# Re-pipelining of the kernel's tail (last two FFN output tiles, residual, PLE gate) with matching changes to pool mapping, SGU head timing and the weight queue

A Trainium2 kernel in Tile, reviewed for correctness before it was run.

## The reference

~~~python
import jax, jax.numpy as jnp
from jax import lax
import numpy as np
D_MODEL = 1024
BATCH = 1
SEQ = 512
DEPTH = 1
CHUNK = 64
PLE_DIM = 256
EPS = 1e-6
D_SGU = 1024
SGU_BLOCK = 128
SGU_HEADS = 8
SGU_HEAD_DIM = D_SGU // SGU_HEADS
D_CONV = 1024
CONV_WIDTH = 31
D_POOL = 1024
POOL_WINDOWS = (2, 4, 8, 16)
POOL_GROUPS = len(POOL_WINDOWS)
POOL_GROUP_DIM = D_POOL // POOL_GROUPS
N_BRANCH = 3
D_IN = 2 * D_SGU + 2 * D_CONV + D_POOL + N_BRANCH * D_MODEL
SPLITS = (2 * D_SGU, 2 * D_SGU + 2 * D_CONV, 2 * D_SGU + 2 * D_CONV + D_POOL)
D_FF = -(-8 * D_MODEL // (3 * 256)) * 256
kernel_name = "hybrid_sgu_conformer_pool_block"
def rms_norm(x, g):
    xf = x.astype(jnp.float32)
    y = xf * lax.rsqrt(jnp.mean(xf * xf, axis=-1, keepdims=True) + EPS)
    return (y * g.astype(jnp.float32)).astype(x.dtype)
def layer_norm(x, g, b):
    xf = x.astype(jnp.float32)
    mu = jnp.mean(xf, axis=-1, keepdims=True)
    xc = xf - mu
    var = jnp.mean(xc * xc, axis=-1, keepdims=True)
    y = xc * lax.rsqrt(var + EPS) * g.astype(jnp.float32) + b.astype(jnp.float32)
    return y.astype(x.dtype)
def sgu_mask():
    c = jnp.arange(SGU_BLOCK) // CHUNK
    return c[None, :] <= c[:, None]
def spatial_gating(z, w_s, b_s, g_v, b_v):
    u, v = jnp.split(z, 2, axis=-1)
    v = layer_norm(v, g_v, b_v)
    bsz, s, _ = v.shape
    nb = s // SGU_BLOCK
    v = v.reshape(bsz, nb, SGU_BLOCK, SGU_HEADS, SGU_HEAD_DIM)
    w = jnp.where(sgu_mask()[None], w_s, jnp.zeros_like(w_s))
    mixed = jnp.einsum('hij,bnjhc->bnihc', w, v) + b_s.T[None, None, :, :, None]
    return u * mixed.reshape(bsz, s, D_SGU)
def conformer_conv(z, w_dw, b_dw, g_ln, b_ln):
    a, gate = jnp.split(z, 2, axis=-1)
    h = a * jax.nn.sigmoid(gate)
    h = lax.conv_general_dilated(
        h, w_dw, window_strides=(1,), padding=((CONV_WIDTH - 1, 0),),
        dimension_numbers=('NWC', 'WIO', 'NWC'),
        feature_group_count=D_CONV) + b_dw
    h = layer_norm(h, g_ln, b_ln)
    return jax.nn.silu(h)
def multiscale_pool(z, w_pool, s_pool):
    bsz, s, _ = z.shape
    zf = z.astype(jnp.float32)
    cs = jnp.cumsum(zf, axis=1)
    t = jnp.arange(1, s + 1, dtype=jnp.float32)
    outs = []
    for gi, w in enumerate(POOL_WINDOWS):
        sl = slice(gi * POOL_GROUP_DIM, (gi + 1) * POOL_GROUP_DIM)
        c = cs[..., sl]
        prev = jnp.pad(c[:, :s - w], ((0, 0), (w, 0), (0, 0)))
        cnt = jnp.minimum(t, float(w))[None, :, None]
        outs.append((c - prev) / cnt - zf[..., sl])
    pooled = jnp.stack(outs, axis=2).astype(z.dtype)
    mixed = jnp.einsum('bsgc,gcd->bsgd', pooled, w_pool)
    return mixed.reshape(bsz, s, D_POOL) * s_pool
def setup_inputs(seed: int = 0) -> dict:
    key = jax.random.key(seed)
    ks = jax.random.split(key, 32)
    f32 = jnp.float32
    def nrm(k, shape, scale):
        return jax.random.normal(k, shape, f32) * scale
    def gain(k, shape):
        return 1.0 + 0.05 * jax.random.normal(k, shape, f32)
    L = DEPTH
    return {
        "x": nrm(ks[0], (BATCH, SEQ, D_MODEL), 1.0),
        "p": nrm(ks[1], (DEPTH, BATCH, SEQ, PLE_DIM), 1.0),
        "g_mix_pre": gain(ks[2], (L, D_MODEL)),
        "w_in": nrm(ks[3], (L, D_MODEL, D_IN), D_MODEL ** -0.5),
        "w_sgu_s": nrm(ks[4], (L, SGU_HEADS, SGU_BLOCK, SGU_BLOCK), SGU_BLOCK ** -0.5),
        "b_sgu_s": 1.0 + 0.1 * jax.random.normal(ks[5], (L, SGU_HEADS, SGU_BLOCK), f32),
        "g_sgu_v": gain(ks[6], (L, D_SGU)),
        "b_sgu_v": nrm(ks[7], (L, D_SGU), 0.02),
        "w_sgu_out": nrm(ks[8], (L, D_SGU, D_MODEL), D_SGU ** -0.5),
        "w_dw": nrm(ks[9], (L, CONV_WIDTH, 1, D_CONV), CONV_WIDTH ** -0.5),
        "b_dw": nrm(ks[10], (L, D_CONV), 0.02),
        "g_conv_ln": gain(ks[11], (L, D_CONV)),
        "b_conv_ln": nrm(ks[12], (L, D_CONV), 0.02),
        "w_conv_out": nrm(ks[13], (L, D_CONV, D_MODEL), D_CONV ** -0.5),
        "w_pool": nrm(ks[14], (L, POOL_GROUPS, POOL_GROUP_DIM, POOL_GROUP_DIM), POOL_GROUP_DIM ** -0.5),
        "s_pool": 1.0 + 0.1 * jax.random.normal(ks[15], (L, D_POOL), f32),
        "w_pool_out": nrm(ks[16], (L, D_POOL, D_MODEL), D_POOL ** -0.5),
        "w_out": nrm(ks[17], (L, D_MODEL, D_MODEL), D_MODEL ** -0.5),
        "g_mix_post": gain(ks[18], (L, D_MODEL)),
        "g_ffn_pre": gain(ks[19], (L, D_MODEL)),
        "w_ffn_in": nrm(ks[20], (L, D_MODEL, 2 * D_FF), D_MODEL ** -0.5),
        "w_ffn_out": nrm(ks[21], (L, D_FF, D_MODEL), D_FF ** -0.5),
        "g_ffn_post": gain(ks[22], (L, D_MODEL)),
        "w_ple": nrm(ks[23], (L, PLE_DIM, D_MODEL), PLE_DIM ** -0.5),
        "w_ple_gate": nrm(ks[24], (L, D_MODEL, D_MODEL), D_MODEL ** -0.5),
    }
def reference(x, p, g_mix_pre, w_in, w_sgu_s, b_sgu_s, g_sgu_v, b_sgu_v, w_sgu_out,
              w_dw, b_dw, g_conv_ln, b_conv_ln, w_conv_out, w_pool, s_pool, w_pool_out,
              w_out, g_mix_post, g_ffn_pre, w_ffn_in, w_ffn_out, g_ffn_post,
              w_ple, w_ple_gate):
    h = x
    bsz, s, _ = x.shape
    for i in range(DEPTH):
        hn = rms_norm(h, g_mix_pre[i])
        proj = hn @ w_in[i]
        z_sgu, z_conv, z_pool, z_gate = jnp.split(proj, SPLITS, axis=-1)
        br_a = spatial_gating(jax.nn.gelu(z_sgu), w_sgu_s[i], b_sgu_s[i],
                              g_sgu_v[i], b_sgu_v[i]) @ w_sgu_out[i]
        br_b = conformer_conv(z_conv, w_dw[i], b_dw[i],
                              g_conv_ln[i], b_conv_ln[i]) @ w_conv_out[i]
        br_c = multiscale_pool(z_pool, w_pool[i], s_pool[i]) @ w_pool_out[i]
        gates = jax.nn.sigmoid(z_gate).reshape(bsz, s, N_BRANCH, D_MODEL)
        merged = gates[:, :, 0] * br_a + gates[:, :, 1] * br_b + gates[:, :, 2] * br_c
        h = h + rms_norm(merged @ w_out[i], g_mix_post[i])
        hn = rms_norm(h, g_ffn_pre[i])
        f_gate, f_up = jnp.split(hn @ w_ffn_in[i], 2, axis=-1)
        f = (jax.nn.silu(f_gate) * f_up) @ w_ffn_out[i]
        h = h + rms_norm(f, g_ffn_post[i])
        h = h + jax.nn.sigmoid(h @ w_ple_gate[i]) * (p[i] @ w_ple[i])
    return h
_drawn_inputs = setup_inputs
def setup_inputs(seed=0):
    import zlib
    import numpy as np
    out = dict(_drawn_inputs(seed))
    spreads = {}
    factors = {'g_sgu_v': 3.367, 'b_sgu_v': 8.0, 'b_dw': 3.926, 'g_conv_ln': 2.706, 'b_conv_ln': 8.0}
    for name, (base, spread) in spreads.items():
        noise = np.random.default_rng([zlib.crc32(name.encode()), seed]).standard_normal(out[name].shape)
        drawn = base * np.exp(spread * noise) if base else spread * noise
        out[name] = __import__('jax').numpy.asarray(drawn.astype(out[name].dtype))
    for name, factor in factors.items():
        out[name] = (out[name] * factor).astype(out[name].dtype)
    return out
~~~

## The kernel before

This version passed the check below.

~~~python
from contextlib import ExitStack, contextmanager
import concourse.bass as bass
import concourse.tile as tile
from concourse import mybir
from concourse._compat import with_exitstack
from concourse.masks import make_identity
F32 = mybir.dt.float32
F32R = mybir.dt.float32r
BF16 = mybir.dt.bfloat16
I32 = mybir.dt.int32
AF = mybir.ActivationFunctionType
ALU = mybir.AluOpType
PSUM = bass.MemoryType.PSUM
P = 128
T = 512
H = 256
D = 1024
KT = D // P
NB = T // P
WIDTH = 31
DFF = 2816
FT = DFF // P
EPS = 1e-6
WINDOWS = (2, 4, 8, 16)
GROUPS = (0, 1, 2, 3)
RSQRT_SEED = 1597404670.0
RSQRT_C1, RSQRT_C2, RSQRT_S = 1.50821101, 0.50740908, 0.375 ** 0.2
HALVES = (slice(0, H), slice(H, T))
FULL = slice(0, T)
VECS = (
    "g_mix_pre", "b_dw", "g_conv_ln", "b_conv_ln", "s_pool",
    "g_mix_post", "g_ffn_pre", "g_ffn_post", "b_sgu_s",
)
N_VEC = len(VECS) * KT
N_RAW = 3
N_FIRST = 2 * N_RAW * P
N_WARM = 8
TAPS = (4, 3, 5, 3, 5)
TAPS_U = 4
STAT_K, STAT_H, STAT_F, PLE_STAT = 4, 7, 2, 2
AHEAD_OUT = (2, 2, 2, 2, 3, 4, 5, 7)
class InOrder:
    def __init__(self, tc):
        self.tc, self.on = tc, False
    def engine(self, engine):
        order = self
        class Engine:
            def __getattr__(self, name):
                op = getattr(engine, name)
                def call(*args, **kw):
                    inst = op(*args, **kw)
                    return order.tc.keep_in_program_order(inst) if order.on else inst
                return call
        return Engine()
    @contextmanager
    def __call__(self, on=True):
        was, self.on = self.on, on
        yield
        self.on = was
@with_exitstack
def hybrid_block(
    ctx: ExitStack,
    tc: tile.TileContext,
    xT, pT, vecs, gb_v, w_first, w_sgu, w_mix, w_pool, w_ffn_in, w_ffn_out, w_ple, w_ple_gate, out,
):
    nc = tc.nc
    order = InOrder(tc)
    dve, act_e, pe = order.engine(nc.vector), order.engine(nc.scalar), order.engine(nc.tensor)
    const = ctx.enter_context(tc.tile_pool(name="const", bufs=1))
    stream = ctx.enter_context(tc.tile_pool(name="stream", bufs=3))
    wide = ctx.enter_context(tc.tile_pool(name="wide", bufs=2))
    act = ctx.enter_context(tc.tile_pool(name="act", bufs=8))
    tmp = ctx.enter_context(tc.tile_pool(name="tmp", bufs=6))
    stat = ctx.enter_context(tc.tile_pool(name="stat", bufs=2))
    dram = ctx.enter_context(tc.tile_pool(name="dram", bufs=1, space=bass.MemoryType.DRAM))
    psum = ctx.enter_context(tc.tile_pool(name="psum", bufs=7, space=PSUM))
    def bank(name):
        return psum.tile([P, T], F32, tag="ps", name=name)
    def wide_tile(name):
        return wide.tile([P, KT, T], F32, tag="wide", name=name)
    def slot(tag, name, dt=F32R, shape=(2, T)):
        return act.tile([P, *shape], dt, tag=tag, name=name, bufs=6 if tag == "tm" else 8)
    def t2(name, n=T):
        return tmp.tile([P, n], F32, tag="t2", name=name)
    def row(name):
        return stat.tile([P, T], F32, tag="row", name=name)
    vec = const.tile([P, N_VEC + WIDTH * KT], F32, name="vec")
    x_all = wide_tile("x_all")
    first_all = wide.tile([P, KT * T], F32, tag="wide", name="first_all")
    first_raw = []
    def first_cuts(k):
        return ((0, 2 * P), (2 * P, N_FIRST)) if k == 0 else ((0, N_FIRST),)
    nc.scalar.dma_start(out=vec[:, :N_VEC], in_=vecs[:, :N_VEC])
    for k in range(KT):
        if k < 5:
            first_raw.append(first_all[:, k * N_FIRST:(k + 1) * N_FIRST])
        else:
            first_raw.append(stream.tile([P, D], F32, tag="raw", name="raw")[:, :N_FIRST])
        nc.sync.dma_start(out=x_all[:, k], in_=xT[:, k])
        for c0, c1 in first_cuts(k):
            nc.sync.dma_start(out=first_raw[k][:, c0:c1], in_=w_first[k][:, c0:c1])
    def col(name, k):
        i = VECS.index(name) * KT + k
        return vec[:, i:i + 1]
    def tap(k, j):
        i = N_VEC + k * WIDTH + j
        return vec[:, i:i + 1]
    mean_mat = const.tile([P, P], F32, name="mean_mat")
    dve.memset(mean_mat, 1.0 / D)
    warm = const.tile([P, 1], F32, name="warm")
    act_e.copy(warm, mean_mat[:, :1])
    warm_up = const.tile([P, T], BF16, name="warm_up")
    dve.memset(warm_up, 0.0)
    ps = psum.tile([P, T], F32, tag="pst", name="ps_warm", bufs=1)
    for _ in range(N_WARM):
        pe.matmul(ps, lhsT=warm_up[:, :P], rhs=warm_up, start=True, stop=True)
    ident = const.tile([P, P], F32, name="ident")
    make_identity(nc, ident)
    cnt_i = const.tile([P, WINDOWS[-1]], I32, name="cnt_i")
    nc.gpsimd.iota(cnt_i, pattern=[[1, WINDOWS[-1]]], base=1, channel_multiplier=0)
    rcnt = const.tile([P, WINDOWS[-1]], F32, name="rcnt")
    dve.tensor_copy(rcnt, cnt_i)
    dve.reciprocal(rcnt, rcnt)
    def split(hi, lo, src):
        act_e.copy(hi, src)
        dve.tensor_tensor(out=lo, in0=src, in1=hi, op=ALU.subtract)
    def split_scaled(hi, lo, src, scale):
        act_e.activation(out=hi, in_=src, func=AF.Copy, scale=scale)
        dve.scalar_tensor_tensor(out=lo, in0=src, scalar=scale, in1=hi,
                                       op0=ALU.mult, op1=ALU.subtract)
    class Weights:
        AHEAD = 2
        def __init__(self):
            self.todo, self.ready = [], []
        def add(self, src, tag=None):
            self.todo.append((src, tag))
        def _next(self):
            src, tag = self.todo.pop(0)
            n = src.shape[1]
            raw = stream.tile([P, D], F32, tag="raw", name="raw")
            nc.sync.dma_start(out=raw[:, :n], in_=src)
            if tag is None:
                hi = stream.tile([P, D], F32R, tag="hi", name="hi")
                lo = stream.tile([P, D], F32R, tag="lo", name="lo")
            else:
                hi = slot(tag, "w_hi", shape=(D,))
                lo = slot(tag, "w_lo", shape=(D,))
            split(hi[:, :n], lo[:, :n], raw[:, :n])
            self.ready.append((hi, lo))
        def ahead(self, n):
            while self.todo and len(self.ready) < n:
                self._next()
        def get(self, ahead=AHEAD):
            self.ahead(1)
            got = self.ready.pop(0)
            self.ahead(ahead)
            return got
    weights = Weights()
    def mm3(out, wh, wl, xh, xl, first, last):
        pe.matmul(out, lhsT=wh, rhs=xh, start=first, stop=False)
        pe.matmul(out, lhsT=wh, rhs=xl, start=False, stop=False)
        pe.matmul(out, lhsT=wl, rhs=xh, start=False, stop=last)
    def blk(w, k):
        return w[:, k * P:(k + 1) * P]
    def product(ps, w, acts, hs=FULL, k0=0, last=True):
        hi, lo = w
        for i, a in enumerate(acts):
            mm3(ps[:, hs], blk(hi, i), blk(lo, i), a[:, 0, hs], a[:, 1, hs],
                k0 + i == 0, last and i == len(acts) - 1)
    def product_k_outer(banks, blocks, acts, hs, ks=range(KT)):
        for k in ks:
            a = acts[k]
            for ps, (hi, lo) in zip(banks, blocks):
                mm3(ps[:, hs], blk(hi, k), blk(lo, k), a[:, 0, hs], a[:, 1, hs],
                    k == 0, k == len(acts) - 1)
    background = []
    def drain(n):
        for _ in range(min(n, len(background))):
            with order():
                background.pop(0)()
    def rsqrt(y, a, t):
        dve.tensor_scalar(out=y.bitcast(I32), in0=a.bitcast(I32), scalar1=-0.5,
                          scalar2=RSQRT_SEED, op0=ALU.mult, op1=ALU.add)
        dve.tensor_tensor(out=t, in0=y, in1=y, op=ALU.mult)
        dve.scalar_tensor_tensor(out=t, in0=t, scalar=-RSQRT_C2 * RSQRT_S, in1=a,
                                 op0=ALU.mult, op1=ALU.mult)
        dve.scalar_tensor_tensor(out=y, in0=t, scalar=RSQRT_C1 * RSQRT_S, in1=y,
                                 op0=ALU.add, op1=ALU.mult)
        dve.tensor_tensor(out=t, in0=y, in1=y, op=ALU.mult)
        dve.tensor_tensor(out=t, in0=t, in1=a, op=ALU.mult)
        dve.scalar_tensor_tensor(out=t, in0=t, scalar=-10.0 / 3.0 * RSQRT_S ** 2, in1=t,
                                 op0=ALU.add, op1=ALU.mult)
        dve.scalar_tensor_tensor(out=y, in0=t, scalar=5.0 * RSQRT_S ** 4, in1=y,
                                 op0=ALU.add, op1=ALU.mult)
    def channel_mean(sums):
        ps = psum.tile([P, T], F32, tag="pst", name="ps_stat", bufs=1)
        ps = ps[:, :sums.shape[1]]
        pe.matmul(ps, lhsT=mean_mat, rhs=sums, start=True, stop=True)
        return ps
    def inv_rms(sums, y):
        rsqrt(y, channel_mean(sums), t2("rs_t", sums.shape[1]))
    def square(src, name="sq"):
        sq = t2(name, src.shape[1])
        act_e.activation(out=sq, in_=src, func=AF.Square)
        return sq
    def add_square(sums, src, i, engine):
        if i == 0:
            act_e.activation(out=sums, in_=src, func=AF.Square)
        else:
            add_sq(sums, square(src), i, engine)
    def add_sq(sums, sq, i, engine):
        if i == 1:
            dve.scalar_tensor_tensor(out=sums, in0=sq, scalar=EPS * D / P, in1=sums,
                                     op0=ALU.add, op1=ALU.add)
        else:
            engine.tensor_tensor(out=sums, in0=sums, in1=sq, op=ALU.add)
    C_U, C_V, C_A, C_G, C_P, C_M = 0, 8, 16, 24, 32, 40
    S_SGU, S_CONV, S_POOL, S_OUT = 64, 72, 80, 88
    N_PAIR = 3
    def add_mix(*blocks):
        for b in blocks:
            weights.add(w_mix[b])
    for k in range(N_RAW, KT):
        add_mix(C_A + k, C_G + k)
    add_mix(*range(C_V, C_V + 8))
    weights.add(w_sgu, "tm")
    add_mix(*range(C_U, C_U + 8))
    SGU_LAG = 4
    for n in range(KT + SGU_LAG):
        if n < KT:
            add_mix(C_M + n)
        if n >= SGU_LAG:
            add_mix(S_SGU + n - SGU_LAG)
    for g in GROUPS:
        add_mix(C_P + 2 * g, C_P + 2 * g + 1)
        if g != GROUPS[0]:
            weights.add(w_pool[g - 1])
    POOL_LAG = 3
    for n in range(KT + POOL_LAG):
        if n < KT:
            add_mix(C_M + 16 + n)
        if n == POOL_LAG - 1:
            weights.add(w_pool[GROUPS[-1]])
        if n >= POOL_LAG:
            add_mix(S_POOL + n - POOL_LAG)
    add_mix(*range(C_M + 8, C_M + 16))
    add_mix(*range(S_CONV, S_CONV + KT))
    add_mix(*range(S_OUT, S_OUT + KT))
    for src in (pT, w_ple[0], w_ple[1]):
        weights.add(src, "tm")
    for b in range(2 * FT):
        weights.add(w_ffn_in[b], "br" if b < 4 else None)
    ffn_out_cuts = ((0, 8), (8, 15), (15, 22))
    N_LAST = 4
    def add_out(n, c):
        c0, c1 = ffn_out_cuts[c]
        weights.add(w_ffn_out[n][:, c0 * P:c1 * P])
    for n in range(KT - 2):
        for c in range(3):
            add_out(n, c)
    for n, c in ((KT - 2, 0), (KT - 1, 0), (KT - 2, 1), (KT - 2, 2)):
        add_out(n, c)
    add_out(KT - 1, 1)
    add_out(KT - 1, 2)
    for n in range(KT):
        weights.add(w_ple_gate[n], "hn" if n == 0 else "tm" if 2 <= n < 4 else None)
    xg = [slot("br", f"xg{k}") for k in range(KT)]
    x_sums = row("x_sums")
    first = []
    for k in range(KT):
        split_scaled(xg[k][:, 0], xg[k][:, 1], x_all[:, k], col("g_mix_pre", k))
        if k < 7:
            pair = [slot("cv" if k < 4 else "tm", "first", shape=(D,)) for _ in range(2)]
        else:
            pair = [stream.tile([P, D], F32R, tag=t, name=t) for t in ("hi", "lo")]
        first.append([w[:, :N_FIRST] for w in pair])
        for c0, c1 in first_cuts(k):
            split(first[k][0][:, c0:c1], first[k][1][:, c0:c1], first_raw[k][:, c0:c1])
    for k in range(KT):
        add_square(x_sums, x_all[:, k], k, nc.gpsimd)
    weights.ahead(2)
    nc.sync.dma_start(out=vec[:, N_VEC:], in_=vecs[:, N_VEC:])
    h_conv = [slot("cv", f"h_conv{i}", F32) for i in range(4)]
    acc = [slot("cv", f"acc{i}", F32) for i in range(4)]
    def h_of(k):
        return h_conv[k // 2][:, k % 2, :]
    def acc_of(k):
        return acc[k // 2][:, k % 2, :]
    def conv_first(k):
        dve.tensor_scalar(out=acc_of(k), in0=h_of(k), scalar1=tap(k, WIDTH - 1),
                                    scalar2=col("b_dw", k), op0=ALU.mult, op1=ALU.add)
    def conv_tap(k, s):
        dve.scalar_tensor_tensor(
            out=acc_of(k)[:, s:], in0=h_of(k)[:, :T - s], scalar=tap(k, WIDTH - 1 - s),
            in1=acc_of(k)[:, s:], op0=ALU.mult, op1=ALU.add)
    def conv_add(k):
        if k == 1:
            nc.gpsimd.tensor_tensor(out=conv_sum, in0=acc_of(0), in1=acc_of(1), op=ALU.add)
        elif k > 1:
            nc.gpsimd.tensor_tensor(out=conv_sum, in0=conv_sum, in1=acc_of(k), op=ALU.add)
    def queue_conv(k):
        background.append(lambda: conv_first(k))
        for s in range(1, WIDTH):
            background.append(lambda s=s: conv_tap(k, s))
        background.append(lambda: conv_add(k))
    def glu(k, ps_a, ps_g, scale=None):
        sig = t2("sig")
        src = ps_g
        if scale is not None:
            dve.tensor_tensor(out=sig, in0=ps_g, in1=scale, op=ALU.mult)
            src = sig
        act_e.activation(out=sig, in_=src, func=AF.Sigmoid)
        if scale is not None:
            dve.tensor_tensor(out=sig, in0=sig, in1=scale, op=ALU.mult)
        dve.tensor_tensor(out=h_of(k), in0=ps_a, in1=sig, op=ALU.mult)
        queue_conv(k)
    hn = [slot("hn", f"hn{k}") for k in range(KT)]
    x_inv = row("x_inv")
    conv_sum = row("conv_sum")
    banks = [bank("ps_first") for _ in range(2 * N_RAW)]
    for k in range(KT):
        if k == STAT_K:
            inv_rms(x_sums, x_inv)
        for i, (w, a) in enumerate(((0, 0), (1, 0), (0, 1))):
            for j, ps in enumerate(banks):
                pe.matmul(ps, lhsT=blk(first[k][w], j), rhs=xg[k][:, a],
                                 start=k == 0 and i == 0, stop=k == KT - 1 and i == 2)
    for i in range(KT):
        t = t2("nrm")
        dve.scalar_tensor_tensor(out=t, in0=x_all[:, i], scalar=col("g_mix_pre", i),
                                       in1=x_inv, op0=ALU.mult, op1=ALU.mult)
        split(hn[i][:, 0], hn[i][:, 1], t)
    for k in range(N_RAW):
        glu(k, banks[2 * k], banks[2 * k + 1], x_inv)
    for k in range(N_RAW, KT):
        pair = []
        for _ in range(2):
            ps = bank("ps_ag")
            product(ps, weights.get(), hn)
            pair.append(ps)
            drain(TAPS[0])
        glu(k, *pair)
    def natural(dst, evacuate, taps):
        for c in range(2):
            banks = [bank("ps_nat") for _ in range(NB)]
            for kk in range(4):
                hi, lo = weights.get()
                for b in range(NB):
                    ts = slice(b * P, (b + 1) * P)
                    for j in range(2):
                        k = 2 * kk + j
                        a = hn[k]
                        ws = slice(j * T, (j + 1) * T)
                        pe.matmul(banks[b], lhsT=a[:, 0, ts], rhs=hi[:, ws],
                                         start=k == 0, stop=False)
                        pe.matmul(banks[b], lhsT=a[:, 1, ts], rhs=hi[:, ws],
                                         start=False, stop=False)
                        pe.matmul(banks[b], lhsT=a[:, 0, ts], rhs=lo[:, ws],
                                         start=False, stop=k == KT - 1)
                drain(taps)
                if kk == 3:
                    for b in range(NB):
                        evacuate(dst, b, c, banks[b])
                yield c, kk
    def blocks_of(t):
        return t.rearrange("p a b -> p (a b)").rearrange("p (n c) -> p n c", n=NB)
    v_all = blocks_of(wide_tile("v_all"))
    v_stats = const.tile([P, NB, 2, 6], F32, name="v_stats")
    def v_gelu(dst, b, c, ps):
        cs = slice(c * T, (c + 1) * T)
        act_e.activation(out=dst[:, b, cs], in_=ps, func=AF.Gelu_apprx_tanh)
        dve.bn_stats(out=v_stats[:, b, c, :], in_=dst[:, b, cs])
    g_bc = slot("tm", "g_bc", F32, (D,))
    nc.sync.dma_start(out=g_bc, in_=gb_v[0:1, :].broadcast_to([P, D]))
    b_bc = slot("tm", "b_bc", F32, (D,))
    nc.sync.dma_start(out=b_bc, in_=gb_v[1:2, :].broadcast_to([P, D]))
    for _ in natural(v_all, v_gelu, TAPS[1]):
        pass
    mv = const.tile([P, NB, 2], F32, name="v_mv")
    for b in range(NB):
        dve.bn_aggr(out=mv[:, b, :], in_=v_stats[:, b])
    v_a = const.tile([P, NB], F32, name="v_a")
    v_y = const.tile([P, NB], F32, name="v_y")
    v_t = const.tile([P, NB], F32, name="v_t")
    dve.tensor_scalar(out=v_a, in0=mv[:, :, 1], scalar1=EPS, scalar2=None, op0=ALU.add)
    rsqrt(v_y, v_a, v_t)
    def v_norm(b):
        dve.tensor_scalar(out=v_all[:, b], in0=v_all[:, b], scalar1=mv[:, b, 0:1],
                                scalar2=v_y[:, b:b + 1], op0=ALU.subtract, op1=ALU.mult)
    def v_gain(b):
        dve.tensor_tensor(out=v_all[:, b], in0=v_all[:, b], in1=g_bc, op=ALU.mult)
        nc.gpsimd.tensor_tensor(out=v_all[:, b], in0=v_all[:, b], in1=b_bc, op=ALU.add)
    background[:0] = [lambda f=f, b=b: f(b) for b in range(NB) for f in (v_norm, v_gain)]
    sg_hi, sg_lo = weights.get()
    for w in (sg_hi, sg_lo):
        masked = w.rearrange("p (h i) -> p h i", h=KT)
        dve.memset(masked[64:128, :, 0:64].bitcast(F32), 0.0)
    u_all = blocks_of(wide_tile("u_all"))
    def u_gelu(dst, b, c, ps):
        act_e.activation(out=dst[:, b, c * T:(c + 1) * T], in_=ps, func=AF.Gelu_apprx_tanh)
    sgu_T = [None] * KT
    gated = [None] * KT
    def mix_head(h):
        cs = slice(h * P, (h + 1) * P)
        vs = slot("tm", "v_split", shape=(2, NB, P))
        split(vs[:, 0], vs[:, 1], v_all[:, :, cs])
        ps = bank("ps_mix")
        mm3(ps, sg_hi[:, cs], sg_lo[:, cs], vs[:, 0], vs[:, 1], True, True)
        gated[h] = t2("gated")
        dve.scalar_tensor_tensor(
            out=gated[h].rearrange("p (n c) -> p n c", n=NB), in0=ps.rearrange("p (n c) -> p n c", n=NB),
            scalar=col("b_sgu_s", h), in1=u_all[:, :, cs], op0=ALU.add, op1=ALU.mult)
    def turn_head(h):
        pt = bank("ps_tr")
        for b in range(NB):
            bs = slice(b * P, (b + 1) * P)
            pe.transpose(out=pt[:, bs], in_=gated[h][:, bs], identity=ident)
        sgu_T[h] = slot("br", f"sgu{h}")
        split(sgu_T[h][:, 0], sgu_T[h][:, 1], pt)
    for c, kk in natural(u_all, u_gelu, TAPS_U):
        if c == 1:
            if kk:
                turn_head(kk - 1)
            mix_head(kk)
    merged = wide_tile("merged")
    def gate_tile(dst, taps):
        ps = bank("ps_gate")
        product(ps, weights.get(), hn)
        act_e.activation(out=dst, in_=ps, func=AF.Sigmoid)
        drain(taps)
    def branch_tile(acts, taps):
        ps = bank("ps_br")
        product(ps, weights.get(), acts)
        drain(taps)
        return ps
    for n in range(KT + SGU_LAG):
        if n < KT:
            gate_tile(merged[:, n, :], TAPS[2])
        if n < SGU_LAG:
            for h in ((3,), (4,), (5, 6), (7,))[n]:
                turn_head(h)
            for h in ((4,), (5, 6), (7,), ())[n]:
                mix_head(h)
        else:
            i = n - SGU_LAG
            ps = branch_tile(sgu_T, TAPS[2])
            dve.tensor_tensor(out=merged[:, i, :], in0=ps, in1=merged[:, i, :], op=ALU.mult)
    z_all = wide_tile("z_all")
    pool_T = [None] * KT
    pooled = [None] * 4
    def pool_windows(gi):
        w = WINDOWS[gi]
        z = z_all[:, 2 * gi:2 * gi + 2, :]
        cur, d = z, 1
        while d < w:
            nxt = slot("tm", "win", F32)
            nc.gpsimd.tensor_tensor(out=nxt[:, :, d:], in0=cur[:, :, d:], in1=cur[:, :, :T - d], op=ALU.add)
            nc.gpsimd.tensor_copy(nxt[:, :, :d], cur[:, :, :d])
            cur, d = nxt, 2 * d
        head = rcnt[:, None, :w].broadcast_to([P, 2, w])
        dve.tensor_tensor(out=cur[:, :, :w], in0=cur[:, :, :w], in1=head, op=ALU.mult)
        dve.tensor_tensor(out=cur[:, :, :w], in0=cur[:, :, :w], in1=z[:, :, :w], op=ALU.subtract)
        dve.scalar_tensor_tensor(out=cur[:, :, w:], in0=cur[:, :, w:], scalar=1.0 / w,
                                       in1=z[:, :, w:], op0=ALU.mult, op1=ALU.subtract)
        hi = slot("tm", "pl_hi")
        lo = slot("tm", "pl_lo")
        split(hi, lo, cur)
        pooled[gi] = hi, lo
    def pool_map(gi):
        wh, wl = weights.get()
        hi, lo = pooled[gi]
        for j in range(2):
            n = 2 * gi + j
            ps = bank("ps_pool")
            for k in range(2):
                s = slice(k * 256 + j * P, k * 256 + (j + 1) * P)
                mm3(ps, wh[:, s], wl[:, s], hi[:, k], lo[:, k], k == 0, k == 1)
            pool_T[n] = slot("br", f"pool{n}")
            split_scaled(pool_T[n][:, 0], pool_T[n][:, 1], ps, col("s_pool", n))
    for g in GROUPS:
        for n in (2 * g, 2 * g + 1):
            ps = bank("ps_z")
            product(ps, weights.get(), hn)
            act_e.copy(z_all[:, n, :], ps)
            drain(TAPS[3])
        pool_windows(g)
        if g != GROUPS[0]:
            pool_map(g - 1)
    gates = []
    for n in range(KT + POOL_LAG):
        if n < KT:
            gates.append(t2("gate"))
            gate_tile(gates[n], TAPS[4])
        if n == POOL_LAG - 1:
            pool_map(GROUPS[-1])
        if n >= POOL_LAG:
            i = n - POOL_LAG
            ps = branch_tile(pool_T, TAPS[4])
            t = t2("br")
            dve.tensor_tensor(out=t, in0=ps, in1=gates[i], op=ALU.mult)
            nc.gpsimd.tensor_tensor(out=merged[:, i, :], in0=merged[:, i, :], in1=t, op=ALU.add)
    drain(len(background))
    ps_mu = channel_mean(conv_sum)
    var_sum = row("var_sum")
    conv_inv = row("conv_inv")
    conv_T = [slot("br", f"conv{k}") for k in range(KT)]
    def ln_center(k):
        dve.tensor_tensor(out=acc_of(k), in0=acc_of(k), in1=ps_mu, op=ALU.subtract)
        add_square(var_sum, acc_of(k), k, nc.gpsimd)
    def ln_out(k):
        a = acc_of(k)
        dve.tensor_tensor(out=a, in0=a, in1=conv_inv, op=ALU.mult)
        act_e.activation(out=a, in_=a, func=AF.Silu, scale=col("g_conv_ln", k), bias=col("b_conv_ln", k))
        split(conv_T[k][:, 0], conv_T[k][:, 1], a)
    for k in range(KT):
        ln_center(k)
    inv_rms(var_sum, conv_inv)
    for k in range(KT):
        ln_out(k)
    gate_b = wide_tile("gate_b")
    for n in range(KT):
        gate_tile(gate_b[:, n, :], 0)
    mix_T = [slot("hn", f"mix{k}") for k in range(KT)]
    for n in range(KT):
        ps = branch_tile(conv_T, 0)
        t = t2("br")
        dve.tensor_tensor(out=t, in0=ps, in1=gate_b[:, n, :], op=ALU.mult)
        dve.tensor_tensor(out=t, in0=t, in1=merged[:, n, :], op=ALU.add)
        split(mix_T[n][:, 0], mix_T[n][:, 1], t)
    o_all = wide_tile("o_all")
    h_all = wide_tile("h_all")
    for k in range(0, KT, 2):
        nc.sync.dma_start(out=h_all[:, k:k + 2], in_=xT[:, k:k + 2])
    class Residual:
        def __init__(self, o, hs, y, dst, scale):
            self.o, self.hs, self.y, self.dst, self.scale = o, hs, y, dst, scale
            self.low = None
        def tile(self, k):
            hs, d, s, h = self.hs, self.dst[k], self.scale(k), h_all[:, k, self.hs]
            t = self.o[:, k, hs]
            dve.tensor_tensor(out=t, in0=t, in1=self.y, op=ALU.mult)
            self.flush()
            dve.tensor_tensor(out=h, in0=h, in1=t, op=ALU.add)
            act_e.activation(out=d[:, 0, hs], in_=h, func=AF.Copy, scale=s)
            self.low = lambda: dve.scalar_tensor_tensor(
                out=d[:, 1, hs], in0=h, scalar=s, in1=d[:, 0, hs], op0=ALU.mult, op1=ALU.subtract)
        def flush(self):
            if self.low:
                self.low()
            self.low = None
    hg = [slot("cv", f"hg{k}") for k in range(KT)]
    o_sums = row("o_sums")
    h_sums = row("h_sums")
    h_inv = row("h_inv")
    def mix_tile(n, w, hs):
        ps = bank("ps_o")
        product(ps, w, mix_T, hs)
        act_e.activation(out=o_all[:, n, hs], in_=ps[:, hs], func=AF.Copy, scale=col("g_mix_post", n))
        if n == 0:
            act_e.activation(out=o_sums[:, hs], in_=ps[:, hs], func=AF.Square)
            return None
        return square(ps[:, hs], "o_sq")
    def add_mixed(sq, n, hs):
        if n:
            add_sq(o_sums[:, hs], sq, n, dve)
    def ffn_gain(k):
        return col("g_ffn_pre", k)
    def square_h(k, hs):
        sq = o_all[:, k, hs] if k else h_sums[:, hs]
        act_e.activation(out=sq, in_=h_all[:, k, hs], func=AF.Square)
    def add_h(k, hs, engine):
        if k:
            add_sq(h_sums[:, hs], o_all[:, k, hs], k, engine)
    ple_dram = dram.tile([P, KT, T], F32, name="ple_dram")
    def ple_tile(n, w, p):
        ps = bank("ps_ple")
        for k in range(2):
            s = slice((2 * (n % 4) + k) * P, (2 * (n % 4) + k + 1) * P)
            ts = slice(k * T, (k + 1) * T)
            mm3(ps, w[0][:, s], w[1][:, s], p[0][:, ts], p[1][:, ts], k == 0, k == 1)
        t = t2("ple_out")
        act_e.copy(t, ps)
        nc.sync.dma_start(out=ple_dram[:, n], in_=t)
    with order():
        for n in range(KT):
            sq = mix_tile(n, weights.get(2), FULL)
            add_mixed(sq, n, FULL)
            weights.ahead(AHEAD_OUT[n])
        p_w, *w_ple_hl = [weights.get(0) for _ in range(3)]
        for n in range(KT):
            if n == PLE_STAT:
                y = t2("o_inv")
                inv_rms(o_sums, y)
                res = Residual(o_all, FULL, y, hg, ffn_gain)
            ple_tile(n, w_ple_hl[n // 4], p_w)
        blocks = [weights.get(0) for _ in range(2 * N_PAIR)]
        for k in range(KT):
            res.tile(k)
            if k > 1:
                add_h(k - 2, FULL, dve)
            if k:
                square_h(k - 1, FULL)
        res.flush()
        square_h(KT - 1, FULL)
        add_h(KT - 2, FULL, dve)
        add_h(KT - 1, FULL, dve)
        banks = [bank("ps_f") for _ in range(2 * N_PAIR)]
        product_k_outer(banks, blocks, hg, FULL, range(STAT_H))
        weights.ahead(2)
        inv_rms(h_sums, h_inv)
        product_k_outer(banks, blocks, hg, FULL, range(STAT_H, KT))
    f_T = []
    def swiglu(ps_g, ps_u):
        i = len(f_T)
        g = t2("silu")
        dve.tensor_tensor(out=g, in0=ps_g, in1=h_inv, op=ALU.mult)
        act_e.activation(out=g, in_=g, func=AF.Silu)
        f = t2("f")
        dve.tensor_tensor(out=f, in0=ps_u, in1=h_inv, op=ALU.mult)
        dve.tensor_tensor(out=f, in0=f, in1=g, op=ALU.mult)
        d = slot("hn" if i < 8 else "br" if i < 16 else "tm", f"f{i}")
        f_T.append(d)
        split(d[:, 0], d[:, 1], f)
    def ffn_tile(ahead=2):
        ps = bank("ps_f")
        product(ps, weights.get(ahead), hg)
        return ps
    with order():
        pair = [ffn_tile(0)]
        swiglu(banks[0], banks[1])
        pair.append(ffn_tile(1))
        swiglu(banks[2], banks[3])
        weights.ahead(2)
        swiglu(banks[4], banks[5])
        swiglu(*pair)
    for i in range(N_PAIR + 1, FT):
        swiglu(ffn_tile(), ffn_tile())
    o2_all = wide_tile("o2_all")
    h2 = [slot("cv", f"h2_{k}") for k in range(KT)]
    f_sums = row("f_sums")
    def evacuate(ps, n, hs):
        act_e.activation(out=o2_all[:, n, hs], in_=ps[:, hs], func=AF.Copy, scale=col("g_ffn_post", n))
        add_square(f_sums[:, hs], ps[:, hs], n, dve)
    def ffn_out(ps, n, c, w, hs=FULL):
        c0, c1 = ffn_out_cuts[c]
        product(ps, w, f_T[c0:c1], hs, c0, c1 == FT)
    for n in range(KT - 2):
        ps = bank("ps_fo")
        for c in range(3):
            ffn_out(ps, n, c, weights.get())
        evacuate(ps, n, FULL)
    ple = [slot("br", f"ple{i}", F32) for i in range(4)]
    for i in range(4):
        nc.sync.dma_start(out=ple[i], in_=ple_dram[:, 2 * i:2 * i + 2])
    lo_half, hi_half = HALVES
    def residual_ffn(hs):
        y = t2("f_inv", H)
        inv_rms(f_sums[:, hs], y)
        return Residual(o2_all, hs, y, h2, lambda k: 1.0)
    def finish(ps, n, hs):
        g = t2("pg", hs.stop - hs.start)
        act_e.activation(out=g, in_=ps[:, hs], func=AF.Sigmoid)
        dve.tensor_tensor(out=g, in0=g, in1=ple[n // 2][:, n % 2, hs], op=ALU.mult)
        dve.tensor_tensor(out=g, in0=g, in1=h_all[:, n, hs], op=ALU.add)
        nc.sync.dma_start(out=out[:, n, hs], in_=g)
    with order():
        ps = bank("ps_fo")
        halves = [bank("ps_fo") for _ in HALVES]
        ffn_out(ps, KT - 2, 0, weights.get(2))
        w = weights.get(1)
        for b, hs in zip(halves, HALVES):
            ffn_out(b, KT - 1, 0, w, hs)
        w = weights.get(1)
        ffn_out(ps, KT - 2, 1, w)
        weights.ahead(3)
        w = weights.get(2)
        ffn_out(ps, KT - 2, 2, w)
        weights.ahead(2)
        evacuate(ps, KT - 2, FULL)
        last = [weights.get(0), weights.get(0)]
        weights.ahead(2)
        for c in (1, 2):
            ffn_out(halves[0], KT - 1, c, last[c - 1], lo_half)
        evacuate(halves[0], KT - 1, lo_half)
        c0, c1 = ffn_out_cuts[1]
        hi, lo = last[0]
        product(halves[1], (hi, lo), f_T[c0:c0 + 3], hi_half, c0, False)
        res = residual_ffn(lo_half)
        product(halves[1], (hi[:, 3 * P:], lo[:, 3 * P:]), f_T[c0 + 3:c1], hi_half, c0 + 3, False)
        for k in range(KT):
            res.tile(k)
        res.flush()
        ffn_out(halves[1], KT - 1, 2, last[1], hi_half)
        evacuate(halves[1], KT - 1, hi_half)
        blocks = [weights.get(0) for _ in range(N_LAST)]
        banks = [bank("ps_pg") for _ in range(N_LAST)]
        product_k_outer(banks, blocks, h2, lo_half, range(STAT_F))
        res = residual_ffn(hi_half)
        for k in range(KT):
            res.tile(k)
        res.flush()
        product_k_outer(banks, blocks, h2, lo_half, range(STAT_F, KT))
        product_k_outer(banks, blocks, h2, hi_half)
        weights.ahead(2)
        for n in range(N_LAST):
            finish(banks[n], n, FULL)
        for n in range(N_LAST, KT):
            w = weights.get()
            for hs in ((FULL,) if n < KT - 1 else HALVES):
                ps = bank("ps_pg")
                product(ps, w, h2, hs)
                finish(ps, n, hs)
def _blocks(w):
    k, n = w.shape
    return w.reshape(k // P, P, n // P, P).transpose(2, 1, 0, 3).reshape(n // P, P, k)
def _wide_blocks(w):
    return w.reshape(4, 2, P, 2, T).transpose(3, 0, 2, 1, 4).reshape(8, P, D)
def _arrays(x, p, g_mix_pre, w_in, w_sgu_s, b_sgu_s, g_sgu_v, b_sgu_v, w_sgu_out, w_dw, b_dw,
            g_conv_ln, b_conv_ln, w_conv_out, w_pool, s_pool, w_pool_out, w_out, g_mix_post,
            g_ffn_pre, w_ffn_in, w_ffn_out, g_ffn_post, w_ple, w_ple_gate):
    import numpy as np
    def per_channel(a):
        return a.reshape(KT, P).T
    named = {
        "g_mix_pre": g_mix_pre, "b_dw": b_dw, "g_conv_ln": g_conv_ln, "b_conv_ln": b_conv_ln,
        "s_pool": s_pool, "g_mix_post": g_mix_post, "g_ffn_pre": g_ffn_pre,
        "g_ffn_post": g_ffn_post, "b_sgu_s": b_sgu_s,
    }
    taps = w_dw[0, :, 0, :].reshape(WIDTH, KT, P).transpose(2, 1, 0).reshape(P, KT * WIDTH)
    w_in = w_in[0]
    both = w_ffn_in[0].reshape(D, 2, FT, P).transpose(0, 2, 1, 3).reshape(D, 2 * DFF)
    return {
        "xT": x[0].T.reshape(KT, P, T).transpose(1, 0, 2),
        "pT": p[0, 0].T.reshape(2, P, T).transpose(1, 0, 2).reshape(P, 2 * T),
        "vecs": np.concatenate([per_channel(named[n][0]) for n in VECS] + [taps], axis=1),
        "gb_v": np.concatenate([g_sgu_v, b_sgu_v], axis=0),
        "w_first": w_in[:, 2 * D:4 * D].reshape(KT, P, 2, KT, P)[:, :, :, :N_RAW]
        .transpose(0, 1, 3, 2, 4).reshape(KT, P, N_FIRST),
        "w_sgu": w_sgu_s[0].transpose(2, 0, 1).reshape(P, D),
        "w_mix": np.concatenate(
            [_wide_blocks(w_in[:, :D]), _wide_blocks(w_in[:, D:2 * D]), _blocks(w_in[:, 2 * D:])]
            + [_blocks(w[0]) for w in (w_sgu_out, w_conv_out, w_pool_out, w_out)], axis=0),
        "w_pool": w_pool[0].reshape(4, 2, P, 256).transpose(0, 2, 1, 3).reshape(4, P, 512),
        "w_ffn_in": _blocks(both),
        "w_ffn_out": _blocks(w_ffn_out[0]),
        "w_ple": w_ple[0].reshape(2, P, 2, 4, P).transpose(2, 1, 3, 0, 4).reshape(2, P, D),
        "w_ple_gate": _blocks(w_ple_gate[0]),
    }
def kernel(**inputs):
    import numpy as np
    import concourse.bacc as bacc
    from concourse.bass_utils import run_bass_kernel_spmd
    nc = bacc.Bacc("TRN2", target_bir_lowering=False, num_devices=1)
    arrays, args = {}, {}
    for name, a in _arrays(**inputs).items():
        a = np.ascontiguousarray(a)
        arrays[f"in_{name}"] = a
        args[name] = nc.dram_tensor(f"in_{name}", a.shape, mybir.dt.from_np(a.dtype), kind="ExternalInput").ap()
    args["out"] = nc.dram_tensor("out_dram", (P, KT, T), F32, kind="ExternalOutput").ap()
    with tile.TileContext(nc, schedule_with_timeline_sim=True) as tc:
        hybrid_block(tc, **args)
    r = run_bass_kernel_spmd(nc, [arrays], core_ids=[0])
    got = np.asarray(r.results[0]["out_dram"])
    return np.ascontiguousarray(got.transpose(1, 0, 2).reshape(D, T).T).reshape(1, T, D)
~~~

## The change

The change aims to keep TensorE busy where the kernel used to wait for statistics and PSUM evacuation. Output tile `KT - 2` is finished in two token halves, and two more PLE-gate blocks (`N_MORE`) are computed while the second half's residual is prepared. Four gate weights are staged in the freed `hn` slots, and the PLE tiles are loaded later. Earlier in the kernel, the third pool map runs in the middle of the first pool gate, and the SGU transposes of heads 0 to 3 trail their heads by one more step.

~~~diff
--- before.py
+++ after.py
@@ -155,19 +155,19 @@
             got = self.ready.pop(0)
             self.ahead(ahead)
             return got
     weights = Weights()
-    def mm3(out, wh, wl, xh, xl, first, last):
-        pe.matmul(out, lhsT=wh, rhs=xh, start=first, stop=False)
-        pe.matmul(out, lhsT=wh, rhs=xl, start=False, stop=False)
-        pe.matmul(out, lhsT=wl, rhs=xh, start=False, stop=last)
+    def mm3(out, wh, wl, xh, xl, first, last, **kw):
+        pe.matmul(out, lhsT=wh, rhs=xh, start=first, stop=False, **kw)
+        pe.matmul(out, lhsT=wh, rhs=xl, start=False, stop=False, **kw)
+        pe.matmul(out, lhsT=wl, rhs=xh, start=False, stop=last, **kw)
     def blk(w, k):
         return w[:, k * P:(k + 1) * P]
-    def product(ps, w, acts, hs=FULL, k0=0, last=True):
+    def product(ps, w, acts, hs=FULL, k0=0, last=True, **kw):
         hi, lo = w
         for i, a in enumerate(acts):
             mm3(ps[:, hs], blk(hi, i), blk(lo, i), a[:, 0, hs], a[:, 1, hs],
-                k0 + i == 0, last and i == len(acts) - 1)
+                k0 + i == 0, last and i == len(acts) - 1, **kw)
     def product_k_outer(banks, blocks, acts, hs, ks=range(KT)):
         for k in ks:
             a = acts[k]
             for ps, (hi, lo) in zip(banks, blocks):
@@ -232,14 +232,16 @@
         if n >= SGU_LAG:
             add_mix(S_SGU + n - SGU_LAG)
     for g in GROUPS:
         add_mix(C_P + 2 * g, C_P + 2 * g + 1)
-        if g != GROUPS[0]:
+        if 0 < g < GROUPS[-1]:
             weights.add(w_pool[g - 1])
     POOL_LAG = 3
     for n in range(KT + POOL_LAG):
         if n < KT:
             add_mix(C_M + 16 + n)
+        if n == 0:
+            weights.add(w_pool[GROUPS[-2]])
         if n == POOL_LAG - 1:
             weights.add(w_pool[GROUPS[-1]])
         if n >= POOL_LAG:
             add_mix(S_POOL + n - POOL_LAG)
@@ -250,21 +252,21 @@
         weights.add(src, "tm")
     for b in range(2 * FT):
         weights.add(w_ffn_in[b], "br" if b < 4 else None)
     ffn_out_cuts = ((0, 8), (8, 15), (15, 22))
-    N_LAST = 4
+    N_LAST, N_MORE = 4, 2
     def add_out(n, c):
         c0, c1 = ffn_out_cuts[c]
         weights.add(w_ffn_out[n][:, c0 * P:c1 * P])
     for n in range(KT - 2):
         for c in range(3):
             add_out(n, c)
-    for n, c in ((KT - 2, 0), (KT - 1, 0), (KT - 2, 1), (KT - 2, 2)):
+    for n, c in ((KT - 2, 0), (KT - 1, 0), (KT - 2, 1), (KT - 2, 2), (KT - 1, 1)):
         add_out(n, c)
-    add_out(KT - 1, 1)
-    add_out(KT - 1, 2)
     for n in range(KT):
-        weights.add(w_ple_gate[n], "hn" if n == 0 else "tm" if 2 <= n < 4 else None)
+        if n == 2:
+            add_out(KT - 1, 2)
+        weights.add(w_ple_gate[n], "hn" if n < N_LAST else None)
     xg = [slot("br", f"xg{k}") for k in range(KT)]
     x_sums = row("x_sums")
     first = []
     for k in range(KT):
@@ -406,11 +408,13 @@
         split(vs[:, 0], vs[:, 1], v_all[:, :, cs])
         ps = bank("ps_mix")
         mm3(ps, sg_hi[:, cs], sg_lo[:, cs], vs[:, 0], vs[:, 1], True, True)
         gated[h] = t2("gated")
-        dve.scalar_tensor_tensor(
-            out=gated[h].rearrange("p (n c) -> p n c", n=NB), in0=ps.rearrange("p (n c) -> p n c", n=NB),
-            scalar=col("b_sgu_s", h), in1=u_all[:, :, cs], op0=ALU.add, op1=ALU.mult)
+        with order():
+            dve.scalar_tensor_tensor(
+                out=gated[h].rearrange("p (n c) -> p n c", n=NB),
+                in0=ps.rearrange("p (n c) -> p n c", n=NB),
+                scalar=col("b_sgu_s", h), in1=u_all[:, :, cs], op0=ALU.add, op1=ALU.mult)
     def turn_head(h):
         pt = bank("ps_tr")
         for b in range(NB):
             bs = slice(b * P, (b + 1) * P)
@@ -418,15 +422,20 @@
         sgu_T[h] = slot("br", f"sgu{h}")
         split(sgu_T[h][:, 0], sgu_T[h][:, 1], pt)
     for c, kk in natural(u_all, u_gelu, TAPS_U):
         if c == 1:
-            if kk:
-                turn_head(kk - 1)
+            if kk > 1:
+                turn_head(kk - 2)
             mix_head(kk)
     merged = wide_tile("merged")
-    def gate_tile(dst, taps):
+    def gate_tile(dst, taps, between=None):
         ps = bank("ps_gate")
-        product(ps, weights.get(), hn)
+        w = weights.get()
+        half = KT // 2 if between else KT
+        product(ps, w, hn[:half], last=not between)
+        if between:
+            between()
+            product(ps, [h[:, half * P:] for h in w], hn[half:], k0=half)
         act_e.activation(out=dst, in_=ps, func=AF.Sigmoid)
         drain(taps)
     def branch_tile(acts, taps):
         ps = bank("ps_br")
@@ -436,9 +445,9 @@
     for n in range(KT + SGU_LAG):
         if n < KT:
             gate_tile(merged[:, n, :], TAPS[2])
         if n < SGU_LAG:
-            for h in ((3,), (4,), (5, 6), (7,))[n]:
+            for h in ((2,), (3, 4), (5, 6), (7,))[n]:
                 turn_head(h)
             for h in ((4,), (5, 6), (7,), ())[n]:
                 mix_head(h)
         else:
@@ -483,15 +492,15 @@
             product(ps, weights.get(), hn)
             act_e.copy(z_all[:, n, :], ps)
             drain(TAPS[3])
         pool_windows(g)
-        if g != GROUPS[0]:
+        if 0 < g < GROUPS[-1]:
             pool_map(g - 1)
     gates = []
     for n in range(KT + POOL_LAG):
         if n < KT:
             gates.append(t2("gate"))
-            gate_tile(gates[n], TAPS[4])
+            gate_tile(gates[n], TAPS[4], (lambda: pool_map(GROUPS[-2])) if n == 0 else None)
         if n == POOL_LAG - 1:
             pool_map(GROUPS[-1])
         if n >= POOL_LAG:
             i = n - POOL_LAG
@@ -640,19 +649,16 @@
     f_sums = row("f_sums")
     def evacuate(ps, n, hs):
         act_e.activation(out=o2_all[:, n, hs], in_=ps[:, hs], func=AF.Copy, scale=col("g_ffn_post", n))
         add_square(f_sums[:, hs], ps[:, hs], n, dve)
-    def ffn_out(ps, n, c, w, hs=FULL):
+    def ffn_out(ps, n, c, w, hs=FULL, **kw):
         c0, c1 = ffn_out_cuts[c]
-        product(ps, w, f_T[c0:c1], hs, c0, c1 == FT)
+        product(ps, w, f_T[c0:c1], hs, c0, c1 == FT, **kw)
     for n in range(KT - 2):
         ps = bank("ps_fo")
         for c in range(3):
             ffn_out(ps, n, c, weights.get())
         evacuate(ps, n, FULL)
-    ple = [slot("br", f"ple{i}", F32) for i in range(4)]
-    for i in range(4):
-        nc.sync.dma_start(out=ple[i], in_=ple_dram[:, 2 * i:2 * i + 2])
     lo_half, hi_half = HALVES
     def residual_ffn(hs):
         y = t2("f_inv", H)
         inv_rms(f_sums[:, hs], y)
@@ -669,43 +675,53 @@
         ffn_out(ps, KT - 2, 0, weights.get(2))
         w = weights.get(1)
         for b, hs in zip(halves, HALVES):
             ffn_out(b, KT - 1, 0, w, hs)
-        w = weights.get(1)
-        ffn_out(ps, KT - 2, 1, w)
         weights.ahead(3)
-        w = weights.get(2)
-        ffn_out(ps, KT - 2, 2, w)
-        weights.ahead(2)
-        evacuate(ps, KT - 2, FULL)
-        last = [weights.get(0), weights.get(0)]
+        ffn_out(ps, KT - 2, 1, weights.get(2))
+        weights.ahead(4)
+        w_last = weights.get(0)
+        late = [weights.get(0)]
+        blocks = [weights.get(0) for _ in range(2)]
+        weights.ahead(1)
+        ffn_out(ps, KT - 2, 2, w_last, lo_half)
+        evacuate(ps, KT - 2, lo_half)
+        late.append(weights.get(0))
         weights.ahead(2)
         for c in (1, 2):
-            ffn_out(halves[0], KT - 1, c, last[c - 1], lo_half)
+            ffn_out(halves[0], KT - 1, c, late[c - 1], lo_half)
         evacuate(halves[0], KT - 1, lo_half)
-        c0, c1 = ffn_out_cuts[1]
-        hi, lo = last[0]
-        product(halves[1], (hi, lo), f_T[c0:c0 + 3], hi_half, c0, False)
+        ffn_out(ps, KT - 2, 2, w_last, hi_half, skip_group_check=True)
         res = residual_ffn(lo_half)
-        product(halves[1], (hi[:, 3 * P:], lo[:, 3 * P:]), f_T[c0 + 3:c1], hi_half, c0 + 3, False)
-        for k in range(KT):
+        evacuate(ps, KT - 2, hi_half)
+        for c in (1, 2):
+            ffn_out(halves[1], KT - 1, c, late[c - 1], hi_half)
+        ple = [slot("br" if i < 2 else "tm", f"ple{i}", F32) for i in range(4)]
+        for i in range(4):
+            nc.sync.dma_start(out=ple[i], in_=ple_dram[:, 2 * i:2 * i + 2])
+        blocks += [weights.get(0) for _ in range(2)]
+        banks = [bank("ps_pg") for _ in range(N_LAST + N_MORE)]
+        product_k_outer(banks, blocks, h2, lo_half, range(STAT_F))
+        res.tile(0)
+        evacuate(halves[1], KT - 1, hi_half)
+        for k in range(1, KT):
             res.tile(k)
         res.flush()
-        ffn_out(halves[1], KT - 1, 2, last[1], hi_half)
-        evacuate(halves[1], KT - 1, hi_half)
-        blocks = [weights.get(0) for _ in range(N_LAST)]
-        banks = [bank("ps_pg") for _ in range(N_LAST)]
-        product_k_outer(banks, blocks, h2, lo_half, range(STAT_F))
+        more = [weights.get(1) for _ in range(N_MORE)]
         res = residual_ffn(hi_half)
         for k in range(KT):
             res.tile(k)
         res.flush()
         product_k_outer(banks, blocks, h2, lo_half, range(STAT_F, KT))
+        for ps, w in zip(banks[N_LAST:], more):
+            product(ps, w, h2, lo_half)
         product_k_outer(banks, blocks, h2, hi_half)
+        for ps, w in zip(banks[N_LAST:], more):
+            product(ps, w, h2, hi_half)
         weights.ahead(2)
-        for n in range(N_LAST):
-            finish(banks[n], n, FULL)
-        for n in range(N_LAST, KT):
+        for n, ps in enumerate(banks):
+            finish(ps, n, FULL)
+        for n in range(len(banks), KT):
             w = weights.get()
             for hs in ((FULL,) if n < KT - 1 else HALVES):
                 ps = bank("ps_pg")
                 product(ps, w, h2, hs)
~~~

## The check

The check is the build for the chip, then a run in the instruction-level simulator with its race detector on. The run must end, and the outputs must be finite and agree with the reference within bounds. The ways it can end:

A. it passes
B. a data race: two accesses to the same memory (SBUF, PSUM or DRAM) that nothing orders, a PSUM bank conflict among them
C. a semaphore race: a wait that different increments can meet, or an increment or clear that is not ordered with a wait and can change what the wait sees
D. deadlock or hang: instructions wait on each other for ever, whether the build finds the cycle, the simulator stops, or the run times out
E. NaN or inf turns up in an output or on the way
F. wrong values: finite, but they differ from the reference by more than the check allows
G. a read of memory that was never written or still holds another tile's data, or an access out of bounds
H. the build refuses the kernel: no space, an operand or instruction that the hardware rules do not allow, or a check of the builder such as low-precision accumulation
I. the chip stops the program with an error

## The review, before the run

**Weight queue against consumption.**
- Pool: `add_mix(C_M + 16 + n)`, then `w_pool[GROUPS[-2]]` at n == 0. `gate_tile` gets the gate block first, and `between()` gets the pool block next, so the orders match. `w_pool[3]` still follows `C_M+18`.
- Tail: the queue is (6,0), (7,0), (6,1), (6,2), (7,1), pg0, pg1, (7,2), pg2 to pg7. The gets take `w_last`=(6,2), `late[0]`=(7,1), `blocks`=pg0,pg1, `late[1]`=(7,2), pg2,pg3, then `more`=pg4,pg5. This is correct.

**Slots.**
- `hn`: pg0 to pg3 need 4 × 2 = 8 slots. These are `f_T[0..7]`, last read by the c=0 chunk of tile 7, which is traced earlier.
- `hi`/`lo` (3 buffers): (7,2) takes the slot of (6,1). pg4, pg5 and pg6 take those of (6,2), (7,1) and (7,2), whose matmuls are all traced earlier.
- In the split gate, the prefetch of `C_M+18` waits for the matmuls of `w_pool[2]` or for the second half of `C_M+16`, whichever frees a slot first. Nothing in that half needs the prefetch.
- `t2` (6): at most two `gated` tiles are outstanding. In the tail the seventh request reuses the first square. No cycle.
- `ple` in `br` and `tm` is loaded after the last traced reads of `f_T[8..21]`.
- PSUM `ps` (7): six `ps_pg` banks plus `halves[1]` make exactly 7. `ps` and `halves[0]` are evacuated before that point.

**PSUM accumulation.** Tile 6 starts at full width. It then accumulates c=2 on the low half, is read there, and later accumulates c=2 on the high half with `skip_group_check=True`. No `start=True` reaches that bank in between, so its written-bits stay set and the sum is right. Same-bank reads and writes are serialised by Tile. The split gate continues with `k0=half`, so it does not restart its group.

**SGU order.** Heads 0 to 3 read columns 0 to 511 of `u_all`, which are evacuated at c=0. Heads 4 to 7 come after c=1. The `order()` around the gating op adds a DVE chain but no cycle.

**Residual to gate: the least trusted place.** `h2` consists of fresh `cv` tiles whose only writer is `Residual.tile`. It writes `d[:, 0, hs]` on ScalarE and `d[:, 1, hs]` through the deferred `low`. The old text ran every low-half `res.tile(k)` and `res.flush()` before the first gate matmul. The new text is:

`product_k_outer(banks, blocks, h2, lo_half, range(STAT_F))`
`res.tile(0)`
`evacuate(halves[1], KT - 1, hi_half)`
`for k in range(1, KT): res.tile(k)`

With `STAT_F = 2`, the first call reads `h2[0]` and `h2[1]`, both the hi and lo parts, over tokens 0 to 255. That is 2 × 4 × 3 = 24 matmuls. At that point in the trace no instruction has written any `h2` tile. `residual_ffn(lo_half)` only computes the inverse RMS and constructs the object.

Tile derives dependencies from trace order. These reads therefore have no producer to wait for, and the later `res.tile(0)` and `res.tile(1)` become writes after a read. `order()` also pins the PE stream, so the matmuls cannot slide behind the residual.

The underlying `cv` slots last held `hg`, the FFN input. The matmuls would read another tile's bytes, which the simulator refuses. If it let them through, contraction blocks 0 and 1 would be wrong for gate blocks 0 to 3 on the low half. The later call over `range(STAT_F, KT)` never redoes them.

The build could instead stop because a slot is granted only at first write, but a refused stale or unwritten read is the more direct outcome.

Chances: A 3%, B 2%, C 1%, D 7%, E 3%, F 5%, G 73%, H 5%, I 1%.

Forecast: G

## The result

The version read memory that it had not written, or went out of bounds.

~~~text
RuntimeError: Attempt to read data for sbuf tensor h2_0_5860 (id: 727) accessed memory that's potentially conflicting with
  - hg0_3839 (line 82, id: 466)
~~~

## The repair

A later version passed the same check. Against the failing version:

~~~diff
--- before.py
+++ after.py
@@ -700,12 +700,12 @@
             nc.sync.dma_start(out=ple[i], in_=ple_dram[:, 2 * i:2 * i + 2])
         blocks += [weights.get(0) for _ in range(2)]
         banks = [bank("ps_pg") for _ in range(N_LAST + N_MORE)]
-        product_k_outer(banks, blocks, h2, lo_half, range(STAT_F))
         res.tile(0)
         evacuate(halves[1], KT - 1, hi_half)
         for k in range(1, KT):
             res.tile(k)
         res.flush()
+        product_k_outer(banks, blocks, h2, lo_half, range(STAT_F))
         more = [weights.get(1) for _ in range(N_MORE)]
         res = residual_ffn(hi_half)
         for k in range(KT):
~~~

## Which parts matter

Each of these was run through the same check:

- only the part of the repair at lines 703 to 703 (from `product_k_outer(banks, blocks, h2, lo_half, range(STAT_F))`) of the failing version: read memory that it had not written, or went out of bounds ("RuntimeError: Attempt to read data for psum tensor ps_pg_6703 (id: 189) accessed memory that's potentially conflicting with /   - ps_fo_6045 (line 78, id: 181)")
- only the part of the repair at lines 709 to 709 (from `more = [weights.get(1) for _ in range(N_MORE)]`) of the failing version: read memory that it had not written, or went out of bounds, as before

## Why

**The fault.** `product_k_outer(banks, blocks, h2, lo_half, range(STAT_F))` is issued before any instruction that writes `h2`. The tiles come from `h2 = [slot("cv", f"h2_{k}") for k in range(KT)]`. Only a `Residual` built with `h2` as its destination fills them:
- `Residual.tile` writes the high part, `d[:, 0, hs]`, on ScalarE.
- The `low` function it stores writes `d[:, 1, hs]`. It runs at the next `flush()`, which is inside the next `tile` call or the explicit `res.flush()`.

`res = residual_ffn(lo_half)` stands earlier, but it only computes the inverse RMS and returns the object. It writes nothing to `h2`.

**How the message comes about.** `STAT_F` is 2, so the early call reads both parts of `h2[0]` and `h2[1]` over tokens 0 to 255. `zip(banks, blocks)` pairs six banks with four blocks, so it issues 2 × 4 × 3 = 24 matmuls.

Dependencies follow the order in which the code issues accesses, so these reads have no earlier writer of `h2` to wait for. The later `res.tile(0)` and `res.tile(1)` become writes after a read. Those writes have to wait for the reads, so nothing moves the matmuls behind the residual; `order()` also keeps the PE stream in program order.

The tag `cv` has eight slots, and its previous eight tiles are `hg[0..7]`. A tile takes its slot at its first write, and `h2[0]` has had none, so its bytes still belong to `hg0`. The tool reports that pair: `h2_0_5860` conflicting with `hg0_3839`.

**What the repair does.** It moves the call behind the loop of `res.tile(k)` and `res.flush()`. By then the high and low parts of all eight tiles are written for the low half, so each matmul has a real producer. That cures the fault and does not merely silence the check.

The two parts are needed together:
- **Deletion alone.** Blocks 0 and 1 of the contraction are never issued for the low half. The first matmul into each of `banks[:4]` is then k == 2, where `k == 0` is false, so it does not start a group and adds to what the bank held wherever the written-bit is set. The run stopped at that: `ps_pg_6703` read while its bytes were those of `ps_fo_6045`.
- **Insertion alone.** The early call stays, so the same failure returns, as the run shows.

Moving the call behind `res.tile(0)` alone would not be enough (not run). At that point `h2[0]` has only its high part and `h2[1]` has nothing.

**What has nothing to do with it.** The repair changes only this move, and the repaired version passed. The reordered weight queue, the split gate, the SGU lag, the halved tile `KT - 2`, `skip_group_check=True`, the two extra gate blocks and the late `ple` loads are therefore all compatible with a pass.

**Not settled.** The message does not say which matmul was refused, nor whether it read the high or the low part. No run shows what the move costs in time.

## On a chip

It would do harm: TensorE would take the old `hg` bytes as contraction blocks 0 and 1 of gate blocks 0 to 3 for tokens 0 to 255, no later call redoes those products, and the result would be wrong output without an error. This rests on the code and on the tool message naming `hg0`; no chip run is shown. For the deletion-only variant, the Trainium skill's "PSUM — Partial Sum Buffer" says that a matmul without the first-in-group flag adds where the written-bit is set, so it would add to an old sum where the earlier `ps_fo` matmuls left that bit set.

## The review in hindsight

The forecast was right, and so was the mechanism. The deciding step was asking who writes `h2` before its first reader: "At that point in the trace no instruction has written any `h2` tile." The review then closed two ways out. It noted that `residual_ffn(lo_half)` only builds the object, and that the later `res.tile` calls become writes after a read, so the matmuls cannot slide behind the residual. It also named the earlier owner of the slots, `hg`, which is the tile in the tool message.

It left a small chance that the build would refuse the kernel; the build did not. Its findings on the weight queue, the slots and the split accumulation agree with the repaired version passing. No real flaw shows.

## What to carry to other kernels

When a consumer is moved earlier to fill an idle engine, find the lines that write each part of each tile it reads, and check that all of them come first in code order. Constructing an object or allocating a tile is not a write, and a deferred write counts only where it is flushed. When an accumulation is split over several calls, moving the first part means deleting and inserting together: without the part that carries `start`, the rest adds to whatever the bank held wherever the written-bit is still set.
